# Small GpSimd instructions after the waits around the indirect gathers of the expert phase

A Trainium2 kernel in raw Bass, reviewed for correctness before it was run.

## The reference

~~~python
import jax, jax.numpy as jnp
from jax import lax
import numpy as np
D_MODEL = 1024
BATCH = 1
SEQ = 128
DEPTH = 1
DEC_BATCH = 1
DEC_SEQ = 512
PAST_LEN = 256
GRID_W = 64
D_CONV = 512
CONV_K = 31
D_MLSTM = 512
N_HEADS = 4
HEAD_DIM = D_MLSTM // N_HEADS
CHUNK = 64
N_GROUPS = 4
EXPERTS_PER_GROUP = 4
N_EXPERTS = N_GROUPS * EXPERTS_PER_GROUP
TOP_K_IN_GROUP = 2
D_EXPERT = 256
N_ADA = 6
EPS = 1e-6
N_IN = 2 * D_CONV + 4 * D_MLSTM + 4 * N_HEADS + 2 * D_MODEL
kernel_name = 'hybrid_conv_mlstm_hmoe_diffusion_step'
def _in_splits():
    s0 = D_CONV
    s1 = 2 * D_CONV
    s2 = s1 + D_MLSTM
    s3 = s2 + D_MLSTM
    s4 = s3 + D_MLSTM
    s5 = s4 + D_MLSTM
    s6 = s5 + 4 * N_HEADS
    s7 = s6 + D_MODEL
    return [s0, s1, s2, s3, s4, s5, s6, s7]
def rms_norm(x, g):
    x32 = x.astype(jnp.float32)
    y = x32 * lax.rsqrt(jnp.mean(x32 * x32, axis=-1, keepdims=True) + EPS)
    return (y * g.astype(jnp.float32)).astype(x.dtype)
def layer_norm(x, g, b):
    x32 = x.astype(jnp.float32)
    mu = jnp.mean(x32, axis=-1, keepdims=True)
    xc = x32 - mu
    y = xc * lax.rsqrt(jnp.mean(xc * xc, axis=-1, keepdims=True) + EPS)
    return (y * g.astype(jnp.float32) + b.astype(jnp.float32)).astype(x.dtype)
def depthwise_conv(u, w, b, grid_w):
    B, T, C = u.shape
    if grid_w is not None:
        rows = T // grid_w
        u = u.reshape(B * rows, grid_w, C)
    y = lax.conv_general_dilated(
        u, w[:, None, :].astype(u.dtype), window_strides=(1,),
        padding=[(CONV_K // 2, CONV_K // 2)],
        dimension_numbers=('NWC', 'WIO', 'NWC'), feature_group_count=C)
    return (y + b.astype(y.dtype)).reshape(B, T, C)
def mlstm_dir(q, k, v, i_pre, f_pre, C0, n0, m0):
    B, H, T, Dh = q.shape
    nc = T // CHUNK
    q = q.astype(jnp.float32) * (HEAD_DIM ** -0.5)
    k = k.astype(jnp.float32)
    v = v.astype(jnp.float32)
    li = i_pre.astype(jnp.float32)
    lf = jax.nn.log_sigmoid(f_pre.astype(jnp.float32))
    def chunks(a):
        return jnp.moveaxis(a.reshape(a.shape[:2] + (nc, CHUNK) + a.shape[3:]), 2, 0)
    causal = jnp.tril(jnp.ones((CHUNK, CHUNK), dtype=bool))
    def step(carry, xs):
        C, n, m = carry
        qc, kc, vc, ic, lfc = xs
        bcum = jnp.cumsum(lfc, axis=-1)
        dmat = bcum[..., :, None] - bcum[..., None, :] + ic[..., None, :]
        dmat = jnp.where(causal, dmat, -jnp.inf)
        m_inter = bcum + m[..., None]
        m_t = jnp.maximum(m_inter, jnp.max(dmat, axis=-1))
        w_intra = jnp.exp(dmat - m_t[..., None])
        w_inter = jnp.exp(m_inter - m_t)
        s = jnp.einsum('bhtd,bhsd->bhts', qc, kc) * w_intra
        num = jnp.einsum('bhts,bhsd->bhtd', s, vc) + w_inter[..., None] * jnp.einsum('bhtd,bhde->bhte', qc, C)
        den = jnp.sum(s, axis=-1) + w_inter * jnp.einsum('bhtd,bhd->bht', qc, n)
        h = num / jnp.maximum(jnp.abs(den), jnp.exp(-m_t))[..., None]
        b_last = bcum[..., -1]
        g = b_last[..., None] - bcum + ic
        m_new = jnp.maximum(b_last + m, jnp.max(g, axis=-1))
        wk = jnp.exp(g - m_new[..., None])
        decay = jnp.exp(b_last + m - m_new)
        C_new = decay[..., None, None] * C + jnp.einsum('bhs,bhsd,bhse->bhde', wk, kc, vc)
        n_new = decay[..., None] * n + jnp.einsum('bhs,bhsd->bhd', wk, kc)
        return (C_new, n_new, m_new), h
    init = (C0.astype(jnp.float32), n0.astype(jnp.float32), m0.astype(jnp.float32))
    (C, n, m), h = lax.scan(step, init, (chunks(q), chunks(k), chunks(v), chunks(li), chunks(lf)))
    h = jnp.moveaxis(h, 0, 2).reshape(B, H, T, Dh)
    return h, (C, n, m)
def bi_mlstm(q, k, v, ig, fg, C0, n0, m0):
    hf, (Cf, nf, mf) = mlstm_dir(q, k, v, ig[:, 0], fg[:, 0], C0[:, 0], n0[:, 0], m0[:, 0])
    flip = lambda a: jnp.flip(a, axis=2)
    hb, (Cb, nb, mb) = mlstm_dir(flip(q), flip(k), flip(v), flip(ig[:, 1]), flip(fg[:, 1]),
                                 C0[:, 1], n0[:, 1], m0[:, 1])
    h = hf + flip(hb)
    return h, (jnp.stack([Cf, Cb], axis=1), jnp.stack([nf, nb], axis=1), jnp.stack([mf, mb], axis=1))
def hier_moe(h, p):
    B, T, D = h.shape
    x = h.reshape(B * T, D)
    gl = (x @ p['w_rg']).astype(jnp.float32) + p['b_rg'].astype(jnp.float32)
    gp = jax.nn.softmax(gl, axis=-1)
    gp_sel, gsel = lax.top_k(gp, 1)
    el = (x @ p['w_re']).astype(jnp.float32) + p['b_re'].astype(jnp.float32)
    el = el.reshape(-1, N_GROUPS, EXPERTS_PER_GROUP)
    el_sel = jnp.take_along_axis(el, gsel[:, :, None], axis=1)[:, 0]
    ep = jax.nn.softmax(el_sel, axis=-1)
    topv, topi = lax.top_k(ep, TOP_K_IN_GROUP)
    topv = topv / jnp.sum(topv, axis=-1, keepdims=True)
    weights = gp_sel * topv
    idx = gsel * EXPERTS_PER_GROUP + topi
    combine = jnp.einsum('nk,nke->ne', weights, jax.nn.one_hot(idx, N_EXPERTS, dtype=jnp.float32))
    combine = combine.astype(h.dtype)
    g = jnp.einsum('nd,edf->nef', x, p['w_e_gate'])
    u = jnp.einsum('nd,edf->nef', x, p['w_e_up'])
    act = jax.nn.silu(g) * u * combine[:, :, None]
    out = jnp.einsum('nef,efd->nd', act, p['w_e_down'])
    return out.reshape(B, T, D)
def trunk_layer(x, mod, C0, n0, m0, grid_w, p):
    B, T, _ = x.shape
    shift1, scale1, gate1, shift2, scale2, gate2 = (mod[:, i, None, :] for i in range(N_ADA))
    h = rms_norm(x, p['norm1_g']) * (1 + scale1) + shift1
    z = h @ p['w_in'] + p['b_in']
    a, ga, q, k, v, o, g_if, g_ma, g_mb = jnp.split(z, _in_splits(), axis=-1)
    u = a * jax.nn.sigmoid(ga)
    u = depthwise_conv(u, p['w_dw'], p['b_dw'], grid_w)
    u = jax.nn.silu(layer_norm(u, p['conv_ln_g'], p['conv_ln_b']))
    br_a = u @ p['w_conv_out']
    to_heads = lambda t: t.reshape(B, T, N_HEADS, HEAD_DIM).transpose(0, 2, 1, 3)
    g_if = (g_if.reshape(B, T, 2, 2, N_HEADS) + p['b_gates']).transpose(0, 2, 3, 4, 1)
    hm, st = bi_mlstm(to_heads(q), to_heads(k), to_heads(v), g_if[:, :, 0], g_if[:, :, 1], C0, n0, m0)
    hm = hm * lax.rsqrt(jnp.mean(hm * hm, axis=-1, keepdims=True) + EPS)
    hm = hm.transpose(0, 2, 1, 3).reshape(B, T, D_MLSTM) * p['mlstm_hn_g'].astype(jnp.float32)
    hm = (jax.nn.sigmoid(o.astype(jnp.float32)) * hm).astype(x.dtype)
    br_b = hm @ p['w_mlstm_out']
    mixed = (jax.nn.sigmoid(g_ma) * br_a + jax.nn.sigmoid(g_mb) * br_b) @ p['w_o']
    x = x + gate1 * mixed
    h2 = rms_norm(x, p['norm2_g']) * (1 + scale2) + shift2
    x = x + gate2 * hier_moe(h2, p)
    return x, st
def setup_inputs(seed: int = 0) -> dict:
    key = jax.random.key(seed)
    ks = jax.random.split(key, 32)
    nrm = lambda k, shape, s: jax.random.normal(k, shape, jnp.float32) * s
    D = D_MODEL
    f_bias = jnp.linspace(3.0, 6.0, N_HEADS, dtype=jnp.float32)
    gate_sel = jnp.array([0.0, 1.0], jnp.float32)[None, None, :, None]
    b_gates = nrm(ks[12], (DEPTH, 2, 2, N_HEADS), 0.1) + gate_sel * f_bias
    return {
        'x_prompt': nrm(ks[0], (BATCH, SEQ, D), 1.0),
        'x_sample': nrm(ks[1], (DEC_BATCH, DEC_SEQ, D), 1.0),
        'state_C': nrm(ks[2], (DEC_BATCH, DEPTH, 2, N_HEADS, HEAD_DIM, HEAD_DIM), 0.3),
        'state_n': nrm(ks[3], (DEC_BATCH, DEPTH, 2, N_HEADS, HEAD_DIM), 0.3),
        'state_m': nrm(ks[4], (DEC_BATCH, DEPTH, 2, N_HEADS), 0.5),
        'c': nrm(ks[5], (DEC_BATCH, D), 1.0),
        'c_ctx': nrm(ks[6], (D,), 1.0),
        'norm1_g': 1.0 + nrm(ks[7], (DEPTH, D), 0.05),
        'w_ada': nrm(ks[8], (DEPTH, D, N_ADA * D), 0.5 * D ** -0.5),
        'b_ada': nrm(ks[9], (DEPTH, N_ADA * D), 0.02),
        'w_in': nrm(ks[10], (DEPTH, D, N_IN), D ** -0.5),
        'b_in': nrm(ks[11], (DEPTH, N_IN), 0.02),
        'b_gates': b_gates,
        'w_dw': nrm(ks[13], (DEPTH, CONV_K, D_CONV), CONV_K ** -0.5),
        'b_dw': nrm(ks[14], (DEPTH, D_CONV), 0.02),
        'conv_ln_g': 1.0 + nrm(ks[15], (DEPTH, D_CONV), 0.05),
        'conv_ln_b': nrm(ks[16], (DEPTH, D_CONV), 0.02),
        'w_conv_out': nrm(ks[17], (DEPTH, D_CONV, D), D_CONV ** -0.5),
        'mlstm_hn_g': 1.0 + nrm(ks[18], (DEPTH, D_MLSTM), 0.05),
        'w_mlstm_out': nrm(ks[19], (DEPTH, D_MLSTM, D), D_MLSTM ** -0.5),
        'w_o': nrm(ks[20], (DEPTH, D, D), D ** -0.5),
        'norm2_g': 1.0 + nrm(ks[21], (DEPTH, D), 0.05),
        'w_rg': nrm(ks[22], (DEPTH, D, N_GROUPS), D ** -0.5),
        'b_rg': nrm(ks[23], (DEPTH, N_GROUPS), 0.01),
        'w_re': nrm(ks[24], (DEPTH, D, N_EXPERTS), D ** -0.5),
        'b_re': nrm(ks[25], (DEPTH, N_EXPERTS), 0.01),
        'w_e_gate': nrm(ks[26], (DEPTH, N_EXPERTS, D, D_EXPERT), D ** -0.5),
        'w_e_up': nrm(ks[27], (DEPTH, N_EXPERTS, D, D_EXPERT), D ** -0.5),
        'w_e_down': nrm(ks[28], (DEPTH, N_EXPERTS, D_EXPERT, D), D_EXPERT ** -0.5),
        'norm_final_g': 1.0 + nrm(ks[29], (D,), 0.05),
    }
def reference(x_prompt, x_sample, state_C, state_n, state_m, c, c_ctx, norm1_g, w_ada, b_ada,
              w_in, b_in, b_gates, w_dw, b_dw, conv_ln_g, conv_ln_b, w_conv_out, mlstm_hn_g,
              w_mlstm_out, w_o, norm2_g, w_rg, b_rg, w_re, b_re, w_e_gate, w_e_up, w_e_down,
              norm_final_g):
    B = x_prompt.shape[0]
    zC = jnp.zeros((B, 2, N_HEADS, HEAD_DIM, HEAD_DIM), jnp.float32)
    zn = jnp.zeros((B, 2, N_HEADS, HEAD_DIM), jnp.float32)
    zm = jnp.zeros((B, 2, N_HEADS), jnp.float32)
    xp, xs = x_prompt, x_sample
    new_C, new_n, new_m = [], [], []
    for l in range(DEPTH):
        p = {
            'norm1_g': norm1_g[l], 'w_in': w_in[l], 'b_in': b_in[l], 'b_gates': b_gates[l],
            'w_dw': w_dw[l], 'b_dw': b_dw[l], 'conv_ln_g': conv_ln_g[l], 'conv_ln_b': conv_ln_b[l],
            'w_conv_out': w_conv_out[l], 'mlstm_hn_g': mlstm_hn_g[l], 'w_mlstm_out': w_mlstm_out[l],
            'w_o': w_o[l], 'norm2_g': norm2_g[l], 'w_rg': w_rg[l], 'b_rg': b_rg[l], 'w_re': w_re[l],
            'b_re': b_re[l], 'w_e_gate': w_e_gate[l], 'w_e_up': w_e_up[l], 'w_e_down': w_e_down[l],
        }
        mod_ctx = (jax.nn.silu(c_ctx)[None, :] @ w_ada[l] + b_ada[l]).reshape(1, N_ADA, D_MODEL)
        mod_lat = (jax.nn.silu(c) @ w_ada[l] + b_ada[l]).reshape(-1, N_ADA, D_MODEL)
        xp, (Cl, nl, ml) = trunk_layer(xp, mod_ctx, zC, zn, zm, None, p)
        new_C.append(Cl)
        new_n.append(nl)
        new_m.append(ml)
        xs, _ = trunk_layer(xs, mod_lat, state_C[:, l], state_n[:, l], state_m[:, l], GRID_W, p)
    new_state_C = jnp.stack(new_C, axis=1)
    new_state_n = jnp.stack(new_n, axis=1)
    new_state_m = jnp.stack(new_m, axis=1)
    y_prompt = rms_norm(xp, norm_final_g)
    y_sample = rms_norm(xs, norm_final_g)
    return (y_prompt, y_sample, new_state_C, new_state_n, new_state_m)
_drawn_inputs = setup_inputs
def setup_inputs(seed=0):
    import zlib
    import numpy as np
    out = dict(_drawn_inputs(seed))
    spreads = {}
    factors = {'state_C': 8.0,
     'state_n': 8.0,
     'state_m': 8.0,
     'b_dw': 8.0,
     'conv_ln_g': 6.649,
     'conv_ln_b': 7.014,
     'mlstm_hn_g': 8.0,
     'norm2_g': 2.88,
     'b_rg': 8.0,
     'b_re': 7.197}
    for name, (base, spread) in spreads.items():
        noise = np.random.default_rng([zlib.crc32(name.encode()), seed]).standard_normal(out[name].shape)
        drawn = base * np.exp(spread * noise) if base else spread * noise
        out[name] = __import__('jax').numpy.asarray(drawn.astype(out[name].dtype))
    for name, factor in factors.items():
        out[name] = (out[name] * factor).astype(out[name].dtype)
    return out
~~~

## The kernel before

This version passed the check below.

Parts that the change does not touch are left out, as marked.

~~~python
from contextlib import ExitStack
import concourse.bass as bass
from concourse import mybir
P = 128
D = 1024
KT = D // P
TP, TL = 128, 512
T = TP + TL
NT = T // P
HALF = T // 2
H, HD = 4, 128
DI = H * HD
CT = DI // P
CK = 31
PADW = CK // 2
GW = 64
ROWS = TL // GW
PITCH = GW + PADW
U0 = PADW
U1 = PADW + TP + PADW
UW = U1 + ROWS * PITCH
YW = UW - 2 * PADW
NE, GE, NG = 16, 4, 4
DE = 256
CAP = P
OVER = 9
NB = NE + OVER
NS = NB + NB % 2
CH = 2048
NRAW = 3
EPS = 1e-6
QS = HD ** -0.5
NEG = -1e30
F32, F32R, BF16, I32 = mybir.dt.float32, mybir.dt.float32r, mybir.dt.bfloat16, mybir.dt.int32
ALU = mybir.AluOpType
ACT = mybir.ActivationFunctionType
AX = mybir.AxisListType.X
MUL, ADD, SUB, MAX, MIN = ALU.mult, ALU.add, ALU.subtract, ALU.max, ALU.min
V_CTX, V_C, V_G1, V_BSH, V_BSC, V_BA, V_BGA, V_BQ, V_BK, V_BV, V_BO, V_BMA, V_BMB, V_BDW, V_LG, V_LB, V_HN, NV = (
    0, 8, 16, 24, 32, 40, 44, 48, 52, 56, 60, 64, 72, 80, 84, 88, 92, 96)
C_A, C_GA, C_Q, C_K, C_V, C_O, C_IF = 0, 512, 1024, 1536, 2048, 2560, 3072
C_MA, C_MB = C_IF + 16, C_IF + 16 + D
# ... lines 43 to 66 left out
UNITS = units()
G0 = len(UNITS)
WCOL = {"a": C_A, "ga": C_GA, "q": C_Q, "k": C_K, "v": C_V, "o": C_O, "gma": C_MA, "gmb": C_MB}
ZKINDS = tuple(WCOL)
# ... lines 71 to 83 left out
TILES, TILES_OF = psum_tiles()
TILE_AT = {m: n for n, m in enumerate(TILES)}
UNIT_AT = {m: n for n, m in enumerate(UNITS)}
def chunk_order(first):
    return [0, 1, 2, 3, 4] if first == 0 else [0, 4, 3, 2, 1]
def build(nc, a, out):
    top = ExitStack()
    block_stack = ExitStack()
    def sem(name):
        return top.enter_context(nc.semaphore(name))
    def keep(name, shape, dt=F32):
        return top.enter_context(nc.sbuf_tensor(name, shape, dt))
    mod_d = nc.dram_tensor("mod_d", [4, 4 * D], F32, kind="Internal").ap()
    h2_d = nc.dram_tensor("h2_d", [T, D], F32, kind="Internal").ap()
    y_d = nc.dram_tensor("y_d", [NS * CAP, D], F32, kind="Internal").ap()
    ident = keep("ident", [P, P])
    identb = keep("identb", [P, P], BF16)
    ones = keep("ones", [P, P])
    onesb = keep("onesb", [P, P], BF16)
    mask = keep("mask", [P, 2, P], BF16)
    vcol = keep("vcol", [P, NV])
    taps = keep("taps", [P, CK * CT])
    cs = keep("cs", [P, 16])
    cst = keep("cst", [P, KT, 4], F32R)
    sel4 = keep("sel4", [4, 2])
    modrow = keep("modrow", [4, 256])
    mod1 = keep("mod1", [P, 16, 2])
    sh1 = keep("sh1", [P, KT, 2])
    sc1 = keep("sc1", [P, KT, 2])
    gbias = keep("gbias", [64, 4])
    m0 = keep("m0", [64, 1])
    rms = keep("rms", [P, 32])
    bqs = keep("bqs", [P, CT])
    lgs = keep("lgs", [P, CT])
    raw = keep("raw", [P, NRAW, CH])
    wh0 = keep("wh0", [P, 3, CH], F32R)
    wl0 = keep("wl0", [P, 3, CH], F32R)
    K = 1024
    spans = []
    def place(name, at, shape, dt=F32):
        with ExitStack() as s:
            if at:
                s.enter_context(nc.sbuf_tensor(f"gap_{name}", [P, int(at)], mybir.dt.uint8))
            t = s.enter_context(nc.sbuf_tensor(name, shape, dt))
        return t
    hh = place("hh", 0, [P, KT, T], F32R)
    hl = place("hl", 20 * K, [P, KT, T], F32R)
    qt = place("qt", 40 * K, [P, H, T])
    kt = place("kt", 50 * K, [P, H, T])
    ktok = place("ktok", 60 * K, [P, H, NT, HD])
    VT0 = 70 * K
    vtok = place("vtok", VT0, [P, H, NT, HD + 1])
    SG0 = 80 * K + 256
    sga = place("sga", SG0, [P, KT, T])
    CV0 = 100 * K + 256
    conv = place("conv", CV0, [P, 5, UW + 2])
    SM0 = 115 * K + 768
    rrow = place("rrow", SM0, [64, T])
    tokg = place("tokg", SM0 + 2560, [P, 3, NT, 8])
    decay = place("decay", SM0 + 3072, [P, 8, NT])
    wt = place("wt", SM0 + 3328, [P, 2, P])
    pt = place("pt", SM0 + 4352, [P, 2, P])
    kw = place("kw", SM0 + 5376, [P, 2, P])
    st = place("st", SM0 + 6400, [P, T])
    cn = place("cn", SM0 + 8960, [P, 2, HD + 1])
    inter = place("inter", SM0 + 8960 + 1056, [P, HD + 1])
    num = place("num", SM0 + 8960 + 1056 + 544, [P, NT, HD + 1])
    dn = place("dn", SM0 + 8960 + 1056 + 544 + 2592, [P, 3, NT])
    cn0 = place("cn0", SM0 + 13248, [P, 2, HD + 1])
    cout = place("cout", SM0 + 13248 + 1056, [P, HD + 1])
    gsum = place("gsum", SM0 + 13248 + 1056 + 544, [64, 2])
    mprev = place("mprev", SM0 + 13248 + 1056 + 576, [64, NT])
    mend = place("mend", SM0 + 13248 + 1056 + 608, [64, 1])
    hf = place("hf", CV0 + 3 * 4 * (UW + 2), [P, NT, HD])
    lnm = place("lnm", SM0, [P, YW])
    lnr = place("lnr", SM0 + 3072, [P, YW])
    lsq = place("lsq", SM0 + 6144, [P, 2, YW])
    hsq = place("hsq", 50 * K, [P, H * NT, HD])
    hrs = place("hrs", SM0 + 12288, [P, 3, H * NT])
    junk = place("junk", SG0, [P, NT, D])
    x5 = place("x5", 40 * K, [P, NT, D])
    vrow = place("vrow", 60 * K, [NV, P])
    drow = place("drow", 61 * K, [CK * CT, P])
    wgr = place("wgr", 62 * K, [P, KT, 16])
    wgh = place("wgh", 63 * K, [P, KT, P], F32R)
    wgl = place("wgl", 67 * K, [P, KT, P], F32R)
    xt = place("xt", SG0, [P, KT, T])
    sgt = place("sgt", 40 * K, [P, 2, T])
    at = place("at", 45 * K, [P, 2, T])
    vt = place("vt", SG0, [P, 2, T])
    gz = place("gz", SG0 + 5 * K, [P, 6, T])
    sgb = place("sgb", 40 * K, [P, KT, T])
    hmt = place("hmt", VT0, [P, H, T])
    ml = place("ml", 40 * K, [P, KT, T], F32R)
    mh = place("mh", SG0, [P, KT, T], F32R)
    mrg = place("mrg", SM0, [P, 2, 2, T])
    x2 = place("x2", 0, [P, NT, D])
    mk = place("mk", 20 * K, [5, 2, D])
    g2n = place("g2n", 28 * K, [P, D])
    tmp = place("tmp", 126 * K, [P, 2, 256])
    bg1 = place("bg1", 60 * K, [P, 2, D])
    bsh = place("bsh", 68 * K, [P, 2, D])
    bsc = place("bsc", CV0, [P, 2, D])
    R0 = CV0 + 8 * K
    lg = place("lg", R0, [P, NT, 20])
    wr = place("wr", R0 + 512, [P, KT, 20])
    rb = place("rb", R0 + 1536, [P, 20])
    iota = place("iota", R0 + 2 * K, [P, P])
    upper = place("upper", R0 + 2560, [P, P], BF16)
    wgt = place("wgt", R0 + 3 * K, [P, NT, 2])
    row_i = place("row_i", R0 + 3 * K + 64, [P, NT, 2], I32)
    slot_i = place("slot_i", R0 + 3 * K + 128, [P, NS], I32)
    expert_i = place("expert_i", R0 + 4 * K + 640, [P, NS], I32)
    pairs_i = place("pairs_i", R0 + 4 * K + 768, [P, 1], I32)
    sel5 = place("sel5", R0 + 3 * K + 320, [5, 2, P])
    h2t = place("h2t", 40 * K, [P, 2, KT, P])
    r1 = place("r1", 48 * K, [P, 20, NT * NE])
    oa = place("oa", 56 * K, [P, 2, NT, P], BF16)
    ob = place("ob", 59 * K, [P, 2, NT, 2, NS], BF16)
    obh = place("obh", 62 * K, [P, NT, NS])
    orow = place("orow", 64 * K, [P, NS - NE, NE])
    picks = place("picks", 65 * K, [P, NT, NE], BF16)
    h2 = place("h2", 20 * K, [P, NT, D])
    scol = place("scol", R0 + 4 * K + 512, [5, 2])
    tokcol = place("tokcol", R0 + 4 * K + 576, [P, 1])
    wh1 = place("wh1", 20 * K, [P, 3, CH], F32R)
    wl1 = place("wl1", 44 * K, [P, 3, CH], F32R)
    xh = place("xh", 68 * K, [P, 2, KT, P], F32R)
    xl = place("xl", 76 * K, [P, 2, KT, P], F32R)
    xg = place("xg", 84 * K, [P, 2, D])
    yy = place("yy", 92 * K, [P, 2, D])
    sil = place("sil", CV0, [P, DE])
    act_ = place("act", CV0 + K, [P, DE])
    slot_b = place("slot_b", CV0 + 4 * K, [P, 2], I32)
    ah = place("ah", CV0 + 2 * K, [P, 2, P], F32R)
    al = place("al", CV0 + 3 * K, [P, 2, P], F32R)
    bg2 = place("bg2", R0 + 5 * K, [P, 2, D])
    gfb = place("gfb", R0 + 13 * K, [P, D])
    ya = place("ya", 20 * K, [P, NT, D])
    yb = place("yb", 40 * K, [P, NT, D])
    yo = place("yo", 60 * K, [P, NT, D])
    fsq = place("fsq", 84 * K, [P, D])
    hsqr = place("hsqr", 76 * K, [P, D])
    plane = lambda n, w: r1[:, n, 0:NT * w].rearrange("p (t w) -> p t w", w=w)
    rexp = [plane(0, NG), plane(1, 1)]
    psum = top.enter_context(nc.psum_tensor("psum", [P, 8, 512], F32))
    flat = psum[:, :, :].rearrange("p b n -> p (b n)")
    x_in, vec_in, gw_in, late_in = sem("x_in"), sem("vec_in"), sem("gw_in"), sem("late_in")
    state_in = [sem(f"state_in{i}") for i in range(2)]
    raw_in = [sem(f"raw_in{i}") for i in range(NRAW)]
    consts = sem("consts")
    late_consts = sem("late_consts")
    hi_done = sem("hi_done")
    lo_done = sem("lo_done")
    z_done = sem("z_done")
    z_free = sem("z_free")
    act_step = sem("act_step")
    dve_step = sem("dve_step")
    pe_start, cols_done = sem("pe_start"), sem("cols_done")
    x_ss, x_inv, x_rstd, x_scaled = sem("x_ss"), sem("x_inv"), sem("x_rstd"), sem("x_scaled")
    xt_turned, xt_free = sem("xt_turned"), sem("xt_free")
    cs_done, cst_hi, cst_lo = sem("cs_done"), sem("cst_hi"), sem("cst_lo")
    gate_in, wg_hi, wg_lo = sem("gate_in"), sem("wg_hi"), sem("wg_lo")
    tiny_done = sem("tiny_done")
    mod_st = sem("mod_st")
    h_hi, h_lo = sem("h_hi"), sem("h_lo")
    h_mod = sem("h_mod")
    u_done = sem("u_done")
    turn_done, turn_free = sem("turn_done"), sem("turn_free")
    gsum_done = sem("gsum_done")
    gate_abs, gate_ln, gate_max = sem("gate_abs"), sem("gate_ln"), sem("gate_max")
    gate_rows, gate_pe, gate_tables = sem("gate_rows"), sem("gate_pe"), sem("gate_tables")
    r_done = sem("r_done")
    st_done, st_free = sem("st_done"), sem("st_free")
    w_done = sem("w_done")
    p_done = sem("p_done")
    mm_done = sem("mm_done")
    t_done = sem("t_done")
    num_done = sem("num_done")
    cout_st, m_st = sem("cout_st"), sem("m_st")
    hn_inv, hn_rstd, hn_scaled, hn_pe, hmt_done = (
        sem(n) for n in ("hn_inv", "hn_rstd", "hn_scaled", "hn_pe", "hmt_done"))
    o_done = sem("o_done")
    conv_step, ln_pe, ln_cent, ln_sq, ln_inv, ln_rstd, ln_norm, ln_y = (
        sem(n) for n in ("conv_step", "ln_pe", "ln_cent", "ln_sq", "ln_inv", "ln_rstd", "ln_norm", "ln_y"))
    sga_done = sem("sga_done")
    b_hi, b_lo = sem("b_hi"), sem("b_lo")
    ab_done, ab_free = sem("ab_done"), sem("ab_free")
    m_sum, m_hi, m_lo = sem("m_sum"), sem("m_hi"), sem("m_lo")
    gb_in = [sem(f"gb_in{i}") for i in range(2)]
    gb_pe, gb_free, gb_dve = sem("gb_pe"), sem("gb_free"), sem("gb_dve")
    bsc_done = sem("bsc_done")
    x2_in, x2_done = sem("x2_in"), sem("x2_done")
    wo_done, wo_free = sem("wo_done"), sem("wo_free")
    h2_ss, h2_inv, h2_rstd, h2_dve, h2_pe, h2_ev, lg_done, lg_free = (
        sem(n) for n in ("h2_ss", "h2_inv", "h2_rstd", "h2_dve", "h2_pe", "h2_ev", "lg_done", "lg_free"))
    h2_st = sem("h2_st")
    rt_x, rt_exp, rt_pe = sem("rt_x"), sem("rt_exp"), sem("rt_pe")
    picked, hots, tables = sem("picked"), sem("hots"), sem("tables")
    e_hi, e_lo, d_hi, d_lo, e_used = (sem(n) for n in ("e_hi", "e_lo", "d_hi", "d_lo", "e_used"))
    slot_set = sem("slot_set")
    xg_in = [sem(f"xg_in{i}") for i in range(2)]
    xt_done, x_hi, x_lo = sem("xt_done"), sem("x_hi"), sem("x_lo")
    gu_done, sil_done, act_done, at_done, a_hi, a_lo, dn_done = (
        sem(n) for n in ("gu_done", "sil_done", "act_done", "at_done", "a_hi", "a_lo", "dn_done"))
    y_act, y_dve = sem("y_act"), sem("y_dve")
    y_st = [sem(f"y_st{i}") for i in range(2)]
    yg_in = [sem(f"yg_in{i}") for i in range(NT)]
    f_scaled, f_both, f_gated, f_sum, f_ss, f_inv, f_rstd, f_out = (
        sem(n) for n in ("f_scaled", "f_both", "f_gated", "f_sum", "f_ss", "f_inv", "f_rstd", "f_out"))
    f_st = sem("f_st")
    VROWS = [(V_CTX, a["c_ctx"]), (V_C, a["c"][0]), (V_G1, a["norm1_g"][0]),
             (V_BSH, a["b_ada"][0, 0:2 * D]), (V_BA, a["b_in"][0, C_A:C_Q]), (V_BQ, a["b_in"][0, C_Q:C_IF]),
             (V_BMA, a["b_in"][0, C_MA:C_MB + D]), (V_BDW, a["b_dw"][0]), (V_LG, a["conv_ln_g"][0]),
             (V_LB, a["conv_ln_b"][0]), (V_HN, a["mlstm_hn_g"][0])]
    def wsrc(kind, i):
        if kind == "ada":
            return a["w_ada"][0, :, i * 256:(i + 1) * 256].rearrange("(k p) n -> p k n", p=P)
        if kind in WCOL:
            c = WCOL[kind] + i * 256
            return a["w_in"][0, :, c:c + 256].rearrange("(k p) n -> p k n", p=P)
        if kind in ("wc", "wm"):
            w = a["w_conv_out" if kind == "wc" else "w_mlstm_out"]
            return w[0, :, i * 512:(i + 1) * 512].rearrange("(k p) n -> p k n", p=P)
        return a["w_o"][0, :, i * 256:(i + 1) * 256].rearrange("(k p) n -> p k n", p=P)
    def chunk(t, slot, rows):
        return t[:, slot, :].rearrange("p (k n) -> p k n", k=rows)
    def lat(plane, width):
        return conv[:, plane, width:width + ROWS * PITCH].rearrange("p (r w) -> p r w", w=PITCH)[:, :, 0:GW]
    def accp(c):
        return 4 if c == 0 else c - 1
    CHAINS = [(h, d) for h in range(H) for d in range(2)]
    hooks = {}
    def raw_owner(g):
        return (g - G0) % 3
    def raw_landed(eng, g):
        eng.wait_ge(raw_in[g % NRAW], 16 * (g // NRAW + 1))
    VEC_IN = 16 * (len(VROWS) + 1)
    GATE_IN = 16 * 8 + 32
    def chunk_used(eng, g):
        kind, i = UNITS[g]
        if TILES_OF[g]:
            eng.wait_ge(z_done, TILES_OF[g][-1][0] + 1)
        elif kind in ("wc", "wm"):
            eng.wait_ge(ab_done, 8 * (i + 1))
        else:
            eng.wait_ge(wo_done, NT * (i + 1))
    def split_matmuls(pe, dst, pairs):
        n = 3 * len(pairs)
        k = 0
        for lh, ll, rh, rl in pairs:
            for left, right in ((lh, rh), (lh, rl), (ll, rh)):
                mm = pe.matmul(dst, left, right, start=(k == 0), stop=(k == n - 1))
                k += 1
        return mm
    def load_mod(eng, j):
        if j >= 2:
            eng.wait_ge(gb_pe, 4 * (j - 1))
        eng.dma_start(mk[0:4, j % 2, :], mod_d[:, j * D:(j + 1) * D]).then_inc(gb_in[j % 2], 16)
        eng.dma_start(mk[4:5, j % 2, :], a["b_ada"][0:1, (j + 2) * D:(j + 3) * D]).then_inc(gb_in[j % 2], 16)
    def h2_out(act, t):
        act.wait_ge(h2_dve, t + 1)
        act.dma_start(h2_d[t * P:(t + 1) * P, :], h2[:, t, :]).then_inc(h2_st, 16)
        if t >= 2:
            act.wait_ge(lg_done, t - 1)
        for q in range(2):
            act.wait_ge(h2_pe, 2 * t + q + 1)
            act.activation(h2t[:, t % 2, 4 * q:4 * q + 4, :],
                           psum[:, (2 * t + q) % 4, :].rearrange("p (k n) -> p k n", k=4), ACT.Copy).then_inc(h2_ev, 1)
    def routing(dve, then):
        four = lambda n: r1[:, n, 0:80].rearrange("p (t g e) -> p t g e", t=NT, g=NG)
        full = lambda n: r1[:, n, 0:80].rearrange("p (t e) -> p t e", t=NT)
        col = lambda n: r1[:, n, 0:NT]
        over = lambda ap, w: ap.unsqueeze(2).to_broadcast([P, NT, w])
        desc = r1[:, 19, 0:NG]
        then(dve.tensor_scalar(desc, iota[:, 0:NG], -1.0, float(NG), MUL, ADD))
        def first_max(src, top, hot, t1, t2):
            then(dve.tensor_reduce(top, src, AX, MAX))
            then(dve.tensor_tensor(t1, src, over(top, NG), ALU.is_ge))
            then(dve.tensor_tensor(t1, t1, desc.unsqueeze(1).to_broadcast([P, NT, NG]), MUL))
            then(dve.tensor_reduce(t2, t1, AX, MAX))
            then(dve.tensor_tensor(hot, t1, over(t2, NG), ALU.is_equal))
        gl, el = lg[:, :, 0:NG], lg[:, :, NG:20].rearrange("p t (g e) -> p t g e", g=NG)
        first_max(gl, col(2), plane(3, NG), plane(4, NG), col(5))
        dve.tensor_tensor(rexp[0], gl, over(col(2), NG), SUB).then_inc(rt_x, 1)
        then(dve.tensor_tensor(four(6), el, plane(3, NG).unsqueeze(3).to_broadcast([P, NT, NG, GE]), MUL))
        then(dve.tensor_reduce(plane(7, GE), four(6).rearrange("p t g e -> p t e g"), AX, ADD))
        first_max(plane(7, GE), col(8), plane(9, GE), plane(4, GE), col(5))
        then(dve.scalar_tensor_tensor(out=plane(10, GE), in0=plane(9, GE), scalar=NEG, in1=plane(7, GE), op0=MUL, op1=ADD))
        first_max(plane(10, GE), col(11), plane(12, GE), plane(4, GE), col(5))
        dve.tensor_tensor(r1[:, 1, 0:NT], col(11), col(8), SUB).then_inc(rt_x, 1)
        for n, hot in ((13, 9), (14, 12)):
            then(dve.tensor_tensor(four(n), plane(3, NG).unsqueeze(3).to_broadcast([P, NT, NG, GE]),
                                   plane(hot, GE).unsqueeze(2).to_broadcast([P, NT, NG, GE]), MUL))
        dve.tensor_tensor(picks[:, :, :], full(13), full(14), ADD).then_inc(picked, 1)
        dve.wait_ge(rt_exp, 2)
        then(dve.tensor_reduce(col(5), rexp[0], AX, ADD))
        then(dve.reciprocal(col(5), col(5)))
        then(dve.tensor_scalar(col(4), r1[:, 1, 0:NT], 1.0, None, ADD))
        then(dve.reciprocal(col(4), col(4)))
        then(dve.tensor_tensor(wgt[:, :, 0], col(4), col(5), MUL))
        then(dve.tensor_tensor(wgt[:, :, 1], wgt[:, :, 0], r1[:, 1, 0:NT], MUL))
        dve.wait_ge(rt_pe, 1)
        pos, q, cnt, ov, incl, base, blk, s = full(2), full(6), r1[:, 7, 0:NE], r1[:, 8, 0:NE], r1[:, 9, 0:NE], r1[:, 10, 0:NE], full(11), full(12)
        then(dve.tensor_copy(pos, psum[:, 5, 0:NT * NE].rearrange("p (t e) -> p t e", t=NT)))
        then(dve.tensor_copy(cnt, psum[:, 5, NT * NE:(NT + 1) * NE]))
        then(dve.tensor_scalar(q, pos, float(CAP), None, ALU.is_ge))
        then(dve.tensor_scalar(ov, cnt, float(CAP), None, ALU.is_gt))
        for k in range(2, -(-T // CAP)):
            then(dve.scalar_tensor_tensor(out=q, in0=pos, scalar=float(k * CAP), in1=q, op0=ALU.is_ge, op1=ADD))
            then(dve.scalar_tensor_tensor(out=ov, in0=cnt, scalar=float(k * CAP), in1=ov, op0=ALU.is_gt, op1=ADD))
        then(dve.tensor_tensor_scan(incl, ones[:, 0:NE], ov, 0.0, MUL, ADD))
        then(dve.tensor_tensor(base, incl, ov, SUB))
        then(dve.scalar_tensor_tensor(out=base, in0=base, scalar=float(NE - 1), in1=iota[:, 0:NE], op0=ADD, op1=SUB))
        wide = lambda ap: ap.unsqueeze(1).to_broadcast([P, NT, NE])
        then(dve.tensor_tensor(blk, q, wide(base), ADD))
        then(dve.tensor_scalar(full(15), q, 0.0, None, ALU.is_gt))
        then(dve.tensor_tensor(blk, blk, full(15), MUL))
        then(dve.tensor_tensor(blk, blk, wide(iota[:, 0:NE]), ADD))
        then(dve.scalar_tensor_tensor(out=s, in0=q, scalar=-float(CAP), in1=pos, op0=MUL, op1=ADD))
        for i, hot in enumerate((13, 14)):
            then(dve.tensor_tensor(full(15), full(hot), blk, MUL))
            then(dve.tensor_reduce(col(16), full(15), AX, ADD))
            then(dve.tensor_tensor(full(15), full(hot), s, MUL))
            then(dve.tensor_reduce(col(17), full(15), AX, ADD))
            then(dve.scalar_tensor_tensor(out=col(18), in0=col(16), scalar=float(CAP), in1=col(17), op0=MUL, op1=ADD))
            then(dve.tensor_copy(row_i[:, :, i], col(18)))
            then(dve.tensor_tensor(oa[:, i, :, :], iota[:, :].unsqueeze(1).to_broadcast([P, NT, P]), over(col(17), P),
                                   ALU.is_equal))
            then(dve.tensor_tensor(obh[:, :, :], iota[:, 0:NS].unsqueeze(1).to_broadcast([P, NT, NS]), over(col(16), NS),
                                   ALU.is_equal))
            then(dve.tensor_scalar(ob[:, i, :, 0, :], obh[:, :, :], tokcol[:, :], None, MUL))
            ins = dve.tensor_tensor(ob[:, i, :, 1, :], obh[:, :, :], over(iota[:, 0:NT], NS), MUL)
            if i == 0:
                then(ins)
        ins.then_inc(hots, 1)
        dve.wait_ge(hots, 1)
        over_e = r1[:, 17, 0:NS - NE]
        then(dve.tensor_tensor(orow[:, :, :], iota[:, 0:NS - NE].unsqueeze(2).to_broadcast([P, NS - NE, NE]),
                               incl.unsqueeze(1).to_broadcast([P, NS - NE, NE]), ALU.is_ge))
        then(dve.tensor_reduce(over_e, orow[:, :, :], AX, ADD))
        then(dve.tensor_scalar(over_e, over_e, float(NE - 1), None, MIN))
        dve.tensor_copy(expert_i[:, 0:NE], iota[:, 0:NE])
        dve.tensor_copy(expert_i[:, NE:NS], over_e)
        odds, pairs = r1[:, 18, 0:(NS - NE) // 2], r1[:, 18, 8:9]
        then(dve.tensor_scalar(odds, iota[:, 0:NS - NE:2], incl[:, NE - 1:NE], None, ALU.is_lt))
        then(dve.tensor_reduce(pairs, odds, AX, ADD))
        dve.tensor_copy(pairs_i[:, :], pairs)
        dve.wait_ge(rt_pe, 2)
        then(dve.tensor_copy(r1[:, 16, 0:2 * NS], psum[:, 6, 0:2 * NS]))
        then(dve.scalar_tensor_tensor(out=r1[:, 17, 0:NS], in0=r1[:, 16, NS:2 * NS], scalar=float(P), in1=r1[:, 16, 0:NS],
                                      op0=MUL, op1=ADD))
        dve.tensor_copy(slot_i[:, :], r1[:, 17, 0:NS]).then_inc(tables, 1)
    def pair_count(eng):
        eng.wait_ge(tables, 1)
        return eng.value_load(pairs_i[0:1, 0:1], min_val=0, max_val=(NS - NE) // 2) + NE // 2
    def over_pairs(eng, pairs, body):
        body(0, True, False)
        with eng.Fori(1, pairs - 1) as j:
            body(j, False, False)
        body(pairs - 1, False, True)
    def experts_pool(pool):
        pool.wait_ge(h2_st, 16 * NT)
        pairs = pair_count(pool)
        def gather(j, s, count):
            pool.tensor_copy(slot_b[:, s:s + 1], slot_i[:, bass.ds(count, 1)]).then_inc(slot_set, 1)
            pool.wait_ge(slot_set, count + 1)
            pool.indirect_dma_start(out=xg[:, s, :], out_offset=None, in_=h2_d,
                                    in_offset=bass.IndirectOffsetOnAxis(ap=slot_b[:, s:s + 1], axis=0),
                                    bounds_check=T - 1).then_inc(xg_in[s], 16)
        def body(j, first, last):
            for s in range(2):
                b = 2 * j + s
                if not last:
                    pool.wait_ge(xt_done, 2 * b + 2)
                    gather(j + 1, s, b + 2)
                pool.wait_ge(d_hi, b + 1)
                pool.tensor_tensor((wl0, wl1)[s][:, 2, :], raw[:, (G0 + 2) % NRAW, :],
                                   (wh0, wh1)[s][:, 2, :].bitcast(F32), SUB).then_inc(d_lo, 1)
        gather(0, 0, 0)
        gather(0, 1, 1)
        over_pairs(pool, pairs, body)
        for i in range(2):
            pool.wait_ge(y_st[i], 16 * pairs)
        for t in range(NT):
            for i, buf in enumerate((ya, yb)):
                pool.indirect_dma_start(out=buf[:, t, :], out_offset=None, in_=y_d,
                                        in_offset=bass.IndirectOffsetOnAxis(ap=row_i[:, t, i:i + 1], axis=0),
                                        bounds_check=NS * CAP - 1).then_inc(yg_in[t], 16)
    block = top.enter_context(nc.Block())
    @block.sync
    def _(sp):
        for t in range(NT):
            src = a["x_prompt"][0] if t == 0 else a["x_sample"][0, (t - 1) * P:t * P, :]
            sp.dma_start(x5[:, t, :], src).then_inc(x_in, 16)
        for g, (kind, i) in enumerate(UNITS):
            if g >= NRAW:
                sp.wait_ge(lo_done, g - NRAW + 1)
            src = wsrc(kind, i)
            sp.dma_start(chunk(raw, g % NRAW, src.shape[1]), src).then_inc(raw_in[g % NRAW], 16)
        def block_weights(b, pick):
            for c, name in enumerate(("w_e_gate", "w_e_up", "w_e_down")):
                g = G0 + c
                if isinstance(b, int) and b == 0:
                    sp.wait_ge(lo_done, g - NRAW + 1)
                elif c == 2:
                    sp.wait_ge(d_lo, b)
                else:
                    sp.wait_ge(e_lo, 2 * b + c - 1)
                src = pick(a[name])
                sp.dma_start(chunk(raw, g % NRAW, src.shape[1]), src).then_inc(raw_in[g % NRAW], 16)
        for b in range(2):
            block_weights(b, lambda w: w[0, b, :, :].rearrange("(k p) n -> p k n", p=P))
        pairs = pair_count(sp)
        with sp.Fori(1, pairs) as j:
            for s in range(2):
                e = sp.value_load(expert_i[0:1, bass.ds(2 * j + s, 1)], min_val=0, max_val=NE - 1)
                block_weights(2 * j + s, lambda w: w[0, bass.ds(e, 1), :, :].rearrange("a (k p) n -> p (a k) n", p=P))
    @block.gpsimd
    def _(pool):
        pool.memset(ident[:, :], 0.0).then_inc(consts, 1)
        pool.memset(identb[:, :], 0.0).then_inc(consts, 1)
        pool.memset(ones[:, :], 1.0).then_inc(consts, 1)
        pool.memset(onesb[:, :], 1.0).then_inc(consts, 1)
        pool.memset(mask[:, :, :], 0.0).then_inc(consts, 1)
        pool.memset(conv[:, :, :], 0.0).then_inc(consts, 1)
        pool.memset(wgh[:, :, :].bitcast(F32), 0.0).then_inc(consts, 1)
        pool.memset(wgl[:, :, :].bitcast(F32), 0.0).then_inc(consts, 1)
        pool.memset(gbias[:, :], 0.0).then_inc(consts, 1)
        pool.memset(m0[:, :], 0.0).then_inc(consts, 1)
        pool.wait_ge(consts, 10)
        for t in (ident, identb):
            pool.affine_select(out=t[:, :], in_=t[:, :], compare_op=ALU.not_equal, fill=1.0, base=0,
                               pattern=[[-1, P]], channel_multiplier=1).then_inc(consts, 1)
        pool.affine_select(out=mask[:, 0, :], in_=mask[:, 0, :], compare_op=ALU.is_ge, fill=NEG, base=0,
                           pattern=[[1, P]], channel_multiplier=-1).then_inc(consts, 1)
        pool.affine_select(out=mask[:, 1, :], in_=mask[:, 1, :], compare_op=ALU.is_ge, fill=NEG, base=0,
                           pattern=[[-1, P]], channel_multiplier=1).then_inc(consts, 1)
        for g in range(G0):
            if g == UNIT_AT["v", 0] - 1:
                pool.wait_ge(h_lo, KT)
                pool.memset(gz[0:64, 5, :], 1.0).then_inc(consts, 1)
                pool.wait_ge(consts, 15)
                pool.memset(gz[0:32, 5, 0:T:P], 0.0).then_inc(consts, 1)
                pool.memset(gz[32:64, 5, P - 1:T:P], 0.0).then_inc(consts, 1)
                pool.wait_ge(consts, 17)
            pool.wait_ge(hi_done, g + 1)
            pool.tensor_tensor(wl0[:, g % 3, :], raw[:, g % NRAW, :], wh0[:, g % 3, :].bitcast(F32),
                               SUB).then_inc(lo_done, 1)
        experts_pool(pool)
    @block.tensor
    def _(pe):
        def turn(dst, src, n=P):
            return pe.transpose(dst, src, ident[0:n, 0:n])
        pe.wait_ge(consts, 14)
        pe.wait_ge(vec_in, VEC_IN)
        turn(psum[:, 4, 0:NV], vrow[:, :], NV)
        turn(psum[:, 4, 128:128 + CK * CT], drow[:, :], CK * CT).then_inc(pe_start, 1)
        for t in range(NT):
            pe.wait_ge(x_scaled, t + 1)
            for q in range(2):
                n = 2 * t + q
                if n >= 4:
                    pe.wait_ge(xt_free, n - 3)
                for k in range(4):
                    mm = turn(psum[:, n % 4, k * P:(k + 1) * P], x5[:, t, (4 * q + k) * P:(4 * q + k + 1) * P])
                mm.then_inc(xt_turned, 1)
        pe.wait_ge(xt_free, 2 * NT)
        pe.wait_ge(cst_lo, 1)
        def tiny(n):
            pe.wait_ge(z_free, TILE_AT["ada", n] + 1)
            for j in range(2):
                mm = pe.matmul(psum[:, 6, 4 * n + 2 * j:4 * n + 2 * j + 2], modrow[:, j * P:(j + 1) * P], sel4[:, :],
                               start=True, stop=True)
            mm.then_inc(tiny_done, 1)
        def open_tile(tile):
            if tile >= 2:
                pe.wait_ge(z_free, tile - 1)
            return 2 * (tile % 2)
        def gemm(tile, wh, wl, hook=None):
            p = open_tile(tile)
            for k in range(KT):
                pe.wait_ge(h_lo, k + 1)
                for x, (w, r) in enumerate(((wh(k), hh), (wh(k), hl), (wl(k), hh))):
                    for q in range(2):
                        mm = pe.matmul(psum[:, p + q, 0:HALF], w, r[:, k, q * HALF:(q + 1) * HALF],
                                       start=(k == 0 and x == 0), stop=(k == KT - 1 and x == 2))
                if hook:
                    hook(k)
            mm.then_inc(z_done, 1)
        def turn_tokens(kind, h):
            pe.wait_ge(z_free, TILE_AT[kind, h] + 1)
            n = h if kind == "v" else H + h
            if n:
                pe.wait_ge(turn_free, n)
            src = vt[:, h % 2, :] if kind == "v" else kt[:, h, :]
            for t in range(NT):
                mm = turn(flat[:, 4 * 512 + t * P:4 * 512 + (t + 1) * P], src[:, t * P:(t + 1) * P])
            mm.then_inc(turn_done, 1)
        def gates_turn():
            pe.wait_ge(gate_rows, 1)
            pe.wait_ge(turn_free, 2 * H)
            for t in range(NT):
                turn(flat[:, 4 * 512 + t * P:4 * 512 + (t + 1) * P], gz[:, 4, t * P:(t + 1) * P])
            for t in range(NT):
                turn(psum[:, 6, t * 64:(t + 1) * 64], gz[0:64, 3, t * P:(t + 1) * P], 64)
            for ci, (h, d) in enumerate(CHAINS):
                col = 64 + 32 * d + h
                mm = pe.matmul(psum[:, 7, ci * NT:(ci + 1) * NT], ident[64:128, col:col + 1].to_broadcast([64, P]),
                               gz[64:128, 4, (0 if d else P - 1):T:P], start=True, stop=True)
            mm.then_inc(gate_pe, 1)
        def exponents(ci):
            h, d = CHAINS[ci]
            if ci:
                pe.wait_ge(w_done, NT * ci)
            row = ident[0:64, 32 * d + h:32 * d + h + 1].to_broadcast([64, P])
            pe.matmul(psum[:, 4, :], row, rrow[:, P:T], start=True, stop=False)
            pe.matmul(psum[:, 4, :], identb[:, :], mask[:, d:d + 1, :].to_broadcast([P, 4, P]), start=False, stop=True)
            pe.matmul(psum[:, 5, 0:P], row, rrow[:, 0:P], start=True, stop=False)
            pe.matmul(psum[:, 5, 0:P], identb[:, :], mask[:, d, :], start=False, stop=True).then_inc(r_done, 1)
# ... lines 604 to 835 left out
    def _(act):
# ... lines 837 to 841 left out
        pair = lambda tile, rows=slice(0, P): psum[rows, 2 * (tile % 2):2 * (tile % 2) + 2, 0:HALF]
        halves = lambda ap: ap.rearrange("p (q n) -> p q n", q=2)
        for row, src in VROWS:
            n = src.shape[0] // P
# ... lines 846 to 1151 left out
    def _(dve):
# ... lines 1153 to 1262 left out
        NSTEP = NT * len(CHAINS)
# ... lines 1264 to 1467 left out
_INS = ["x_prompt", "x_sample", "state_C", "state_n", "state_m", "c", "c_ctx", "norm1_g", "w_ada", "b_ada", "w_in", "b_in",
        "b_gates", "w_dw", "b_dw", "conv_ln_g", "conv_ln_b", "w_conv_out", "mlstm_hn_g", "w_mlstm_out", "w_o", "norm2_g",
        "w_rg", "b_rg", "w_re", "b_re", "w_e_gate", "w_e_up", "w_e_down", "norm_final_g"]
_OUTS = [("y_prompt", (1, TP, D)), ("y_sample", (1, TL, D)), ("new_C", (1, 1, 2, H, HD, HD)), ("new_n", (1, 1, 2, H, HD)),
         ("new_m", (1, 1, 2, H))]
def kernel(**inputs):
# ... lines 1474 to 1478 left out
    for name in _INS:
        x = np.ascontiguousarray(inputs[name])
        arrays[f"in_{name}"] = x
        a[name] = nc.dram_tensor(f"in_{name}", x.shape, mybir.dt.from_np(x.dtype), kind="ExternalInput").ap()
    for name, shape in _OUTS:
        out[name] = nc.dram_tensor(f"out_{name}", shape, F32, kind="ExternalOutput").ap()
# ... lines 1485 to 1488 left out
~~~

## The change

The GpSimd program of the expert phase waits on semaphores whose targets are computed at run time, then copies a slot column or starts an indirect DMA. The change puts a tiny integer add, `carry`, right after three of those waits, so that a plain engine instruction sits between each wait and the dynamically addressed copy or the gather. The add reads the offset column in question and writes a one-word scratch tile, `tick`, which nothing reads. Row tables, gathers, semaphore counts and arithmetic are meant to stay the same.

~~~diff
--- before.py
+++ after.py
@@ -216,8 +216,9 @@
     act_ = place("act", CV0 + K, [P, DE])
     slot_b = place("slot_b", CV0 + 4 * K, [P, 2], I32)
     ah = place("ah", CV0 + 2 * K, [P, 2, P], F32R)
     al = place("al", CV0 + 3 * K, [P, 2, P], F32R)
+    tick = place("tick", CV0 + 4 * K + 64, [P, 1], I32)
     bg2 = place("bg2", R0 + 5 * K, [P, 2, D])
     gfb = place("gfb", R0 + 13 * K, [P, D])
     ya = place("ya", 20 * K, [P, NT, D])
     yb = place("yb", 40 * K, [P, NT, D])
@@ -444,19 +445,23 @@
         body(pairs - 1, False, True)
     def experts_pool(pool):
         pool.wait_ge(h2_st, 16 * NT)
         pairs = pair_count(pool)
+        def carry(ap):
+            pool.tensor_tensor(tick[:, :], ap, ap, ADD)
         def gather(j, s, count):
             pool.tensor_copy(slot_b[:, s:s + 1], slot_i[:, bass.ds(count, 1)]).then_inc(slot_set, 1)
             pool.wait_ge(slot_set, count + 1)
+            carry(slot_b[:, s:s + 1])
             pool.indirect_dma_start(out=xg[:, s, :], out_offset=None, in_=h2_d,
                                     in_offset=bass.IndirectOffsetOnAxis(ap=slot_b[:, s:s + 1], axis=0),
                                     bounds_check=T - 1).then_inc(xg_in[s], 16)
         def body(j, first, last):
             for s in range(2):
                 b = 2 * j + s
                 if not last:
                     pool.wait_ge(xt_done, 2 * b + 2)
+                    carry(slot_b[:, s:s + 1])
                     gather(j + 1, s, b + 2)
                 pool.wait_ge(d_hi, b + 1)
                 pool.tensor_tensor((wl0, wl1)[s][:, 2, :], raw[:, (G0 + 2) % NRAW, :],
                                    (wh0, wh1)[s][:, 2, :].bitcast(F32), SUB).then_inc(d_lo, 1)
@@ -464,8 +469,9 @@
         gather(0, 1, 1)
         over_pairs(pool, pairs, body)
         for i in range(2):
             pool.wait_ge(y_st[i], 16 * pairs)
+        carry(row_i[:, 0, 0:1])
         for t in range(NT):
             for i, buf in enumerate((ya, yb)):
                 pool.indirect_dma_start(out=buf[:, t, :], out_offset=None, in_=y_d,
                                         in_offset=bass.IndirectOffsetOnAxis(ap=row_i[:, t, i:i + 1], axis=0),
~~~

## The check

The check is the build for the chip, then a run in the instruction-level simulator with its race detector on. The run must end, and the outputs must be finite and agree with the reference within bounds. The ways it can end:

A. it passes
B. a data race: two accesses to the same memory (SBUF, PSUM or DRAM) that nothing orders, a PSUM bank conflict among them
C. a semaphore race: a wait that different increments can meet, or an increment or clear that is not ordered with a wait and can change what the wait sees
D. deadlock or hang: instructions wait on each other for ever, whether the build finds the cycle, the simulator stops, or the run times out
E. NaN or inf turns up in an output or on the way
F. wrong values: finite, but they differ from the reference by more than the check allows
G. a read of memory that was never written or still holds another tile's data, or an access out of bounds
H. the build refuses the kernel: no space, an operand or instruction that the hardware rules do not allow, or a check of the builder such as low-precision accumulation
I. the chip stops the program with an error

## The review, before the run

**Placement of `tick`.** CV0 is 100K+256. `tick` occupies CV0+4K+64 to CV0+4K+68.
- In the expert phase `sil`, `act_`, `ah` and `al` fill CV0 to CV0+4K, and `slot_b` takes the next 8 bytes. R0 starts at CV0+8K, and `yy` ends at 100K. Nothing live overlaps.
- In the tail, `ya`, `yb`, `yo` and `fsq` end at or below 88K, and `bg2` starts at R0+5K. No overlap.

**Earlier tenants of those bytes.** `conv` belongs to a much earlier phase. `bsc` covers CV0 to CV0+8K and feeds the h2 computation. The first `carry` comes after `pool.wait_ge(h2_st, 16 * NT)`. Those stores follow `act.wait_ge(h2_dve, t + 1)` for all five tiles. `slot_b` already relied on the same chain inside the same `bsc` range.

**Uninitialised reads.**
- The `carry` in `gather` follows the copy into that `slot_b` column and `pool.wait_ge(slot_set, count + 1)`.
- The `carry` in `body` reads column s, which was filled by `gather(0, s, s)` or the previous trip.
- `row_i[:, 0, 0:1]` is written by VectorE before `hots` and `tables`. `pair_count` waits for `tables`.
- `tick` is never read.

**Counts.** `carry` increments nothing. Copies still number 2·pairs (16 to 26). `gather(j + 1, s, b + 2)` is the copy with index b+2, so its wait for b+3 remains exact. The `xt_done`, `d_hi`, `y_st` and `xg_in` counts do not change, so no new cycle of waits appears.

**Gather ordering.** `slot_b` is rewritten only after `xt_done` reaches 2b+2, which covers the gather that used that column. The wait before each DMA still stands ahead of it in program order. The extra add only reads the offsets, so it cannot conflict with the DMA's read of them. The tail gathers still follow both `y_st` waits.

**Operands.** All three operands are `[P, 1]` int32 in SBUF. The Trainium skill's GPSIMD Engine Reference allows a 32-bit integer add when both inputs and the output share the dtype, and calls it exact. The offset 64 respects 4-byte alignment, and `row_i` already sits at a similar offset. No PSUM is involved.

**Least trusted place: GpSimd against itself on `tick` and `slot_b`.**
- Take `gather(0, 1, 1)` followed by `body(0)`. The gather's `carry` writes `tick` and increments nothing. Pool then waits for `xt_done` ≥ 2, and the `carry` in `body` writes `tick` again. `xt_done` for block 0 does not prove that the earlier add finished.
- That same `carry` reads `slot_b[:, 0:1]`, and the next instruction overwrites the column with no wait between. This is a write after a read on one engine.
- The second `carry` of each trip is safer, because `slot_set` comes from a copy that is later in Pool order than the first `carry`.

Both doubtful pairs are same-engine and run in program order, over identical partitions. The skill's GPSIMD Engine Reference says core k always serves partitions 16k to 16k+15. The hazard it names is reading what a different core wrote. Each core therefore writes its own words of `tick` in order, and reads its part of `slot_b` before replacing it.

Neither pair is a read of fresh data without a wait: the only read after write, on `slot_b`, has the `slot_set` wait. A detector that demands a semaphore for every same-engine overwrite would still object. The file waits between overlapping memsets of `gz` (`pool.wait_ge(consts, 15)`), which is mild evidence of such strictness, or only caution.

**Numerics.** `tick` feeds nothing, so outputs match the earlier version.

Chances: A 0.68, B 0.22, C 0.01, D 0.02, E 0.01, F 0.01, G 0.01, H 0.03, I 0.01.

Forecast: A

## The result

The version failed with a data race.

~~~text
RaceCondition: Single-core race (core 0)
WRITE(tick) without proper synchronization with prior op WRITE(tick) which is Pool instruction #79, but this WRITE is only synchronized with Pool instructions through #78.
Prior Instruction I-401 :  PL TensorTensor wait:S[slot_set]>=2 out=[dt.int32@tick_set:[[1, 128], [1, 1]]] in=[dt.int32@slot_b_set+1:[[2, 128], [1, 1]], dt.int32@slot_b_set+1:[[2, 128], [1, 1]]] op=AluOpType.add 
Current Instruction I-406 :  PL TensorTensor wait:S[xt_done]>=2 out=[dt.int32@tick_set:[[1, 128], [1, 1]]] in=[dt.int32@slot_b_set:[[2, 128], [1, 1]], dt.int32@slot_b_set:[[2, 128], [1, 1]]] op=AluOpType.add 
~~~

## The repair

A later version passed the same check. Against the failing version:

~~~diff
--- before.py
+++ after.py
@@ -211,19 +211,19 @@
     xh = place("xh", 68 * K, [P, 2, KT, P], F32R)
     xl = place("xl", 76 * K, [P, 2, KT, P], F32R)
     xg = place("xg", 84 * K, [P, 2, D])
     yy = place("yy", 92 * K, [P, 2, D])
     sil = place("sil", CV0, [P, DE])
     act_ = place("act", CV0 + K, [P, DE])
     slot_b = place("slot_b", CV0 + 4 * K, [P, 2], I32)
     ah = place("ah", CV0 + 2 * K, [P, 2, P], F32R)
     al = place("al", CV0 + 3 * K, [P, 2, P], F32R)
-    tick = place("tick", CV0 + 4 * K + 64, [P, 1], I32)
+    tick = place("tick", CV0 + 4 * K + 64, [P, 3], I32)
     bg2 = place("bg2", R0 + 5 * K, [P, 2, D])
     gfb = place("gfb", R0 + 13 * K, [P, D])
     ya = place("ya", 20 * K, [P, NT, D])
     yb = place("yb", 40 * K, [P, NT, D])
     yo = place("yo", 60 * K, [P, NT, D])
     fsq = place("fsq", 84 * K, [P, D])
     hsqr = place("hsqr", 76 * K, [P, D])
     plane = lambda n, w: r1[:, n, 0:NT * w].rearrange("p (t w) -> p t w", w=w)
     rexp = [plane(0, NG), plane(1, 1)]
@@ -440,43 +440,43 @@
         return eng.value_load(pairs_i[0:1, 0:1], min_val=0, max_val=(NS - NE) // 2) + NE // 2
     def over_pairs(eng, pairs, body):
         body(0, True, False)
         with eng.Fori(1, pairs - 1) as j:
             body(j, False, False)
         body(pairs - 1, False, True)
     def experts_pool(pool):
         pool.wait_ge(h2_st, 16 * NT)
         pairs = pair_count(pool)
-        def carry(ap):
-            pool.tensor_tensor(tick[:, :], ap, ap, ADD)
+        def carry(n, ap):
+            pool.tensor_tensor(tick[:, n:n + 1], ap, ap, ADD)
         def gather(j, s, count):
             pool.tensor_copy(slot_b[:, s:s + 1], slot_i[:, bass.ds(count, 1)]).then_inc(slot_set, 1)
             pool.wait_ge(slot_set, count + 1)
-            carry(slot_b[:, s:s + 1])
+            carry(0, slot_b[:, s:s + 1])
             pool.indirect_dma_start(out=xg[:, s, :], out_offset=None, in_=h2_d,
                                     in_offset=bass.IndirectOffsetOnAxis(ap=slot_b[:, s:s + 1], axis=0),
                                     bounds_check=T - 1).then_inc(xg_in[s], 16)
         def body(j, first, last):
             for s in range(2):
                 b = 2 * j + s
                 if not last:
                     pool.wait_ge(xt_done, 2 * b + 2)
-                    carry(slot_b[:, s:s + 1])
+                    carry(1, slot_i[:, 0:1])
                     gather(j + 1, s, b + 2)
                 pool.wait_ge(d_hi, b + 1)
                 pool.tensor_tensor((wl0, wl1)[s][:, 2, :], raw[:, (G0 + 2) % NRAW, :],
                                    (wh0, wh1)[s][:, 2, :].bitcast(F32), SUB).then_inc(d_lo, 1)
         gather(0, 0, 0)
         gather(0, 1, 1)
         over_pairs(pool, pairs, body)
         for i in range(2):
             pool.wait_ge(y_st[i], 16 * pairs)
-        carry(row_i[:, 0, 0:1])
+        carry(2, row_i[:, 0, 0:1])
         for t in range(NT):
             for i, buf in enumerate((ya, yb)):
                 pool.indirect_dma_start(out=buf[:, t, :], out_offset=None, in_=y_d,
                                         in_offset=bass.IndirectOffsetOnAxis(ap=row_i[:, t, i:i + 1], axis=0),
                                         bounds_check=NS * CAP - 1).then_inc(yg_in[t], 16)
     block = top.enter_context(nc.Block())
     @block.sync
     def _(sp):
         for t in range(NT):
~~~

## Which parts matter

Each of these was run through the same check:

- only the part of the repair at lines 220 to 220 (from `tick = place("tick", CV0 + 4 * K + 64, [P, 1], I32)`) of the failing version: was refused by the build ("AssertionError: tensor_tensor free size mismatch: AP[0] has 3 elements per partition, AP[1] has 1 elements per partition /   line 539, in _: experts_pool(pool) /   line 468, in experts_pool: gather(0, 0, 0)")
- the repair without its part at lines 220 to 220 (from `tick = place("tick", CV0 + 4 * K + 64, [P, 1], I32)`) of the failing version: was refused by the build ("IndexError: slice (Some(1), Some(2), None) for dimension 1 is out of range [0, 1] for [128, 1] /   line 470, in experts_pool: over_pairs(pool, pairs, body) /   line 442, in over_pairs: body(0, True, False)")

## Why

**The two writes.** Every call of `carry` writes the same word per partition: `pool.tensor_tensor(tick[:, :], ap, ap, ADD)`. It increments no semaphore, so no wait can cover it directly; in the code shown its completion has to be inferred from a wait that covers a later Pool instruction.

**Prior instruction, I-401.** It waits for `slot_set` >= 2 and reads the second column of `slot_b`. In `gather(0, 1, 1)` the wait is `count + 1` = 2 and s = 1, so this is the `carry` of that gather. The message calls it Pool instruction #79.

**Current instruction, I-406.** It waits for `xt_done` >= 2 and reads the first column. In `body(0, True, False)` with s = 0, b is 0 and `2 * b + 2` is 2. It is the first `carry` inside `body`.

**What orders them.** The wait for `slot_set` >= 2 proves that the `tensor_copy` of `gather(0, 1, 1)` finished. That copy stands just before the `carry`, which fits "only synchronized with Pool instructions through #78"; that #78 is this copy is inferred. The wait on `xt_done` concerns the first gathered block, whose DMA was issued before `gather(0, 1, 1)` began. It adds nothing later, so the second write to `tick` is not ordered after #79.

**Why the earlier pair did not fire.** The `carry` of `gather(0, 0, 0)` also writes `tick` before I-401. I-401 waits on an increment by a copy that comes after that `carry` in Pool order, and the detector accepted this.

Each later `carry` in `body` likewise follows the `carry` of the preceding gather with no `slot_set` wait between. There a `d_lo` increment by Pool also lies between the two, and whether the `xt_done` wait covers it depends on engine code that is left out. The run stopped at the first pair, so this is not run.

**What removes it.** `carry` takes a column number and `tick` gets three columns.
- Gathers write column 0. Between two such writes there is always the newer gather's copy, and the newer write waits on it.
- `body` writes column 1. Between two such writes lies a gather's copy with its `slot_set` wait.
- The tail writes column 2 once.

The clashing pair no longer shares an address. For `tick` this cures the reported overlap by separate storage; no wait is added.

**What the part runs decide.** Widening `tick` alone was refused with "tensor_tensor free size mismatch", and the other lines without the widening were refused with an `IndexError`. They show only that the two parts need each other to build. They do not separate the lines inside the second part.

**Not settled.**
- `carry(1, slot_i[:, 0:1])` replaces a read of `slot_b[:, s:s + 1]`, a column that the next copy overwrites with no wait between. This is a second suspect pair that the message does not name. Whether the detector would report it after the column split is not run.
- The tail column may not be needed. The `y_st` waits probably follow the last `d_lo` increment of Pool, which comes after the last gather's `carry`, but the engine code in between is left out.
- The smallest repair may be two columns with the old reads kept; not run.

## On a chip

Probably only the checker objects: nothing in the code shown reads `tick`, and the suspect `slot_b` read feeds only `tick`, so the order in which these adds take effect changes no output. The Trainium skill's GPSIMD Engine Reference says a core starts the next instruction when it finishes its own share and always serves the same partitions, and it names reads of another core's partitions as the hazard. No run on a chip is shown.

## The review in hindsight

The review found the exact pair: the `carry` of `gather(0, 1, 1)` against the first one in `body(0)`. It also said why the wait does not help: "`xt_done` for block 0 does not prove that the earlier add finished." It then forecast A, with 0.22 on B.

What went wrong was the weight put on "Both doubtful pairs are same-engine and run in program order, over identical partitions." The sentence is true, but the forecast took what the chip's cores do as what the race detector would probably accept. The check includes the detector, so whether the result could change was beside the point.

The code held a direct parallel. Pool fills `gz[0:64, 5, :]` with ones, waits with `pool.wait_ge(consts, 15)`, and only then overwrites part of it. Both are Pool writes with no read between, the same kind of pair as on `tick`. The review quoted this wait and set it aside as "mild evidence of such strictness, or only caution". Its remark that a detector "that demands a semaphore for every same-engine overwrite would still object" already described the outcome.

Its finding that the second `carry` of each trip is safer because of `slot_set` was right, and it explains why the repaired column 0 holds.

## What to carry to other kernels

When a change adds instructions that write a shared scratch word, list successive writers of that word even if nobody reads it and all run on one engine. For each pair, look for a wait that covers the earlier writer itself; in this run the detector also accepted a wait on a later Pool copy, whereas a wait covering only the instruction just before the earlier writer was reported as a race. Where nothing reads the scratch, giving writers that no wait orders separate words, as the passing version does, avoids the pair. Judge against what the check tests as well as against what the chip would compute.
